# A change to a kernel

A Trainium2 kernel in raw Bass. Each change is traced through the code before it is run; then its result is given, and at the end why.

## The inputs

From the reference program:

~~~python
D_MODEL = 1024
BATCH = 1
SEQ = 1024
DEPTH = 2
CHUNK = 64
Q_BLOCK = 128
A_WIDTH = D_MODEL // 2
CONV_WIDTH = 31
B_WIDTH = D_MODEL // 2
LRU_BLOCKS = 8
LRU_BLOCK_DIM = B_WIDTH // LRU_BLOCKS
LRU_CONV_WIDTH = 4
LRU_C = 8.0
IN_WIDTH = 2 * A_WIDTH + 2 * B_WIDTH
DIFF_HEADS = D_MODEL // 128
DIFF_HEAD_DIM = 64
DIFF_V_DIM = 2 * DIFF_HEAD_DIM
QK_WIDTH = DIFF_HEADS * 2 * DIFF_HEAD_DIM
V_WIDTH = DIFF_HEADS * DIFF_V_DIM
ROPE_THETA = 10000.0
D_FF = ((8 * D_MODEL // 3 + 255) // 256) * 256
LN_EPS = 1e-5
DN_ALPHA = (2 * DEPTH) ** 0.25
DN_BETA = (8 * DEPTH) ** -0.25
N_EVEN = (DEPTH + 1) // 2
N_ODD = DEPTH // 2
NEG_INF = -1e30
DEPTH_2 = 1
N_MLSTM_HEADS = 4
MLSTM_WIDTH = D_MODEL // 2
V_HEAD_DIM = MLSTM_WIDTH // N_MLSTM_HEADS
QK_HEAD_DIM = V_HEAD_DIM // 2
QK_WIDTH_2 = N_MLSTM_HEADS * QK_HEAD_DIM
N_GATES = 4 * N_MLSTM_HEADS
CHUNK_2 = 128
N_FOURIER_GROUPS = 4
FOURIER_WIDTH = D_MODEL - MLSTM_WIDTH
FOURIER_GROUP_DIM = FOURIER_WIDTH // N_FOURIER_GROUPS
def setup_inputs(seed=0):
    out = dict(first_inputs(seed))
    for name, value in second_inputs(seed + 1).items():
        if name != "x":
            out[name + "_2"] = value
    return out
def setup_inputs(seed=0):
    import zlib
    import numpy as np
    out = dict(_drawn_inputs(seed))
    spreads = {}
    factors = {'even_cnorm_b': 3.012, 'even_b_a': 33.071, 'even_b_x': 8.0, 'odd_subln_g': 3.354}
    for name, (base, spread) in spreads.items():
        noise = np.random.default_rng([zlib.crc32(name.encode()), seed]).standard_normal(out[name].shape)
        drawn = base * np.exp(spread * noise) if base else spread * noise
        out[name] = __import__('jax').numpy.asarray(drawn.astype(out[name].dtype))
    for name, factor in factors.items():
        out[name] = (out[name] * factor).astype(out[name].dtype)
    return out
~~~

## The kernel

This version passes the check below. Parts that the changes do not touch are left out, as marked.

~~~python
import math
from contextlib import ExitStack
import numpy as np
import concourse.bass as bass
from concourse import mybir
F32 = mybir.dt.float32
F32R = mybir.dt.float32r
ACT = mybir.ActivationFunctionType
ALU = mybir.AluOpType
AX = mybir.AxisListType.X
P = 128
D = 1024
S = 1024
DB = D // P
HALF = 512
NT = S // P
# ... lines 17 to 32 left out
NEG = -1e30
MH = 4
MDK = 64
MDV = 128
# ... lines 37 to 52 left out
def program(nc, io, out, stop=99):
# ... lines 54 to 61 left out
    stage = [sb(f"stage{k}", [P, D]) for k in range(2)]
# ... lines 63 to 65 left out
    ident = sb("ident", [P, P])
# ... lines 67 to 72 left out
    ps = [ctx.enter_context(nc.psum_tensor(f"ps{k}", [P, S], F32)) for k in range(4)]
# ... lines 74 to 94 left out
    def load(sp, g, i, k):
        slot, src = (g.base + k) % 2, g.src(i, k)
        sp.wait_ge(w_split, g.base + 2 * i + k + 1)
        sp.dma_start(stage[slot][:, 0:src.shape[-1]], src).then_inc(w_landed[slot], 16)
    def load_all(sp, g, following, beside=None):
# ... lines 100 to 111 left out
    def split_hi(act, g, i, k):
        slot = (g.base + k) % 2
        act.wait_ge(w_landed[slot], 16 * ((g.base + k) // 2 + 1) + 16 * i)
        act.wait_ge(mm_done, g.base + 2 * i + k + 1)
        act.activation(whi[slot][:], stage[slot][:], ACT.Copy).then_inc(w_hi, 1)
    def split_lo(dve, g, i, k):
        slot = (g.base + k) % 2
        dve.wait_ge(w_hi, g.base + 2 * i + k + 1)
        dve.tensor_tensor(wlo[slot][:], stage[slot][:], whi[slot][:].bitcast(F32), ALU.subtract).then_inc(w_split, 1)
# ... lines 121 to 136 left out
    def pairs(eng, g, body):
        with eng.Fori(0, g.n // 2) as i:
            body(i)
# ... lines 140 to 145 left out
    plan = {}
# ... lines 147 to 165 left out
    def after(g):
        n = order.index(g)
        return order[n + 1] if n + 1 < len(order) else None
# ... lines 169 to 195 left out
    def layer_norm(name, src, nblk, gain, bias, dst, func=None, split_at=0, split=True):
        base, sbase = lns[0], ln_splits[0]
# ... lines 198 to 205 left out
        with nc.Block(no_gpsimd_drain=True) as block:
# ... lines 207 to 228 left out
            def _(dve):
                def statistics(t, par):
                    dve.wait_ge(ln_tok, base + t + 1)
                    for k in range(nsub):
                        done = dve.bn_stats(stats[:, par, k, :], ps[par][:, k * HALF:(k + 1) * HALF])
                    done.then_inc(ln_stats, 1)
                    dve.wait_ge(ln_stats, base + t + 1)
                    dve.bn_aggr(mv[:, par, :], stats[:, par, 0:nsub, :]).then_inc(ln_aggr, 1)
                def normalise(t, par):
                    dve.wait_ge(ln_sd, base + t + 1)
                    dve.reciprocal(rstd[:, par, :], sd[:, par, :]).then_inc(ln_rstd, 1)
                    dve.wait_ge(ln_rstd, base + t + 1)
                    dve.tensor_scalar(xn[:, par, :], ps[par][:, 0:nblk * P], mv[:, par, 0:1], rstd[:, par, :],
                                      ALU.subtract, ALU.mult).then_inc(ln_norm, 1)
# ... lines 243 to 252 left out
                def _(pool):
                    for t in range(NT):
                        pool.wait_ge(ln_hi, sbase + t + 1)
                        pool.tensor_tensor(xl[:, split_at:split_at + nblk, t * P:(t + 1) * P], target(t, t % 2),
                                           xh[:, split_at:split_at + nblk, t * P:(t + 1) * P].bitcast(F32),
                                           ALU.subtract).then_inc(ln_lo, 1)
# ... lines 259 to 288 left out
    def ahead(eng, g, split, rest):
        def body(i, last=False):
            for k in range(2):
                if not (last and k):
                    split(eng, g, i, k + 1)
                rest(i, k)
# ... lines 295 to 300 left out
    def product_pe(pe, g, kb, hi, lo, ready=None):
        def body(i):
            for k in range(2):
                mm_unit(pe, g, i, k, kb, hi, lo, ready)
# ... lines 305 to 307 left out
    def residual_dve(dve, g, scale, beside=None):
# ... lines 309 to 318 left out
            def _(sp):
                load_all(sp, g, after(g))
            @block.scalar
            def _(act):
                split_act(act, g)
            @block.vector
            def _(dve):
                residual_dve(dve, g, scale)
            @block.tensor
            def _(pe):
                product_pe(pe, g, kb, hi, lo)
    ffn_pairs = [0]
    def swiglu(layer):
# ... lines 332 to 342 left out
        with nc.Block(no_gpsimd_drain=True) as block:
# ... lines 344 to 355 left out
            def _(act):
                for n, (up, down, kb, base, ada_at) in enumerate(runs):
                    def body(i):
                        split_hi(act, up, i, 1)
                        act.wait_ge(mm_done, up.base + 2 * i + 3)
                        act.wait_ge(acc_free, up.base + 2 * i + 2)
                        act.activation(g_t[:], ps[up.base % 2][:], ACT.Silu).then_inc(acc_free, 1)
                        split_hi(act, up, i, 2)
                        act.wait_ge(acc_free, up.base + 2 * i + 4)
                        act.activation(hh[:, bass.ds(i, 1), :].rearrange("p a n -> p (a n)"), h_t[:], ACT.Copy).then_inc(hh_ready, 1)
# ... lines 366 to 371 left out
            def _(dve):
                for n, (up, down, kb, base, ada_at) in enumerate(runs):
                    def body(i):
# ... lines 375 to 396 left out
            def _(pe):
                for up, down, kb, base, ada_at in runs:
                    def ready(b):
                        if b == 0:
                            pe.wait_ge(h_split, base + kb - 1)
                        if b == kb - 1:
                            pe.wait_ge(h_split, base + kb)
                    product_pe(pe, up, DB, xh, xl)
                    product_pe(pe, down, kb, hh, hl, ready)
# ... lines 406 to 428 left out
    with nc.Block(no_gpsimd_drain=True) as block:
        @block.sync
        def _(sp):
            start_sync(sp)
            load_all(sp, gin0, after(gin0))
        @block.tensor
        def _(pe):
            def ready(b):
                pe.wait_ge(xl_ready, b + 1)
            product_pe(pe, gin0, DB, xh, xl, ready)
# ... lines 439 to 456 left out
        def _(dve):
# ... lines 458 to 461 left out
            with dve.Fori(0, AB) as i:
                u = gin0.base + UPB * i
                def tap(t, h, taps_n, pad, out, w, b, done):
                    dst = out[:, bass.ds(i, 1), h * HALF:(h + 1) * HALF].rearrange("p a n -> p (a n)")
                    src = pad[:, h * HALF + t:h * HALF + t + HALF]
# ... lines 467 to 503 left out
    with nc.Block(no_gpsimd_drain=True) as block:
        @block.gpsimd
        def _(pool):
            pool.memset(w_gates[:], 0.0).then_inc(wg_zero, 1)
        @block.sync
        def _(sp):
            sp.wait_ge(wg_zero, 1)
            for k, w in enumerate(("w_a", "w_x")):
                for half in range(2):
                    q = slice(half * 64, half * 64 + 64)
                    sp.dma_start(w_gates[q, k, :, q], io[w][half]).then_inc(wg_in, 16)
# ... lines 515 to 526 left out
        def _(act):
# ... lines 528 to 531 left out
            act.activation(sp_l[:, 1, :], sp_l[:, 0, :], ACT.Exp, scale=-1.0).then_inc(sp_step, 1)
            act.wait_ge(sp_step, 2)
            act.activation(sp_l[:, 2, :], sp_l[:, 1, :], ACT.Ln, bias=1.0).then_inc(sp_step, 1)
            with act.Fori(0, AB) as j:
# ... lines 536 to 540 left out
                act.activation(v_t[:], g_r[:], ACT.Tanh, scale=sp_l[:, 0, :][:, bass.ds(j, 1)]).then_inc(decays, 1)
                act.activation(a_t[:], g_r[:], ACT.Exp, scale=sp_l[:, 1, :][:, bass.ds(j, 1)]).then_inc(decays, 1)
# ... lines 543 to 548 left out
        def _(dve):
            at, n = COLS["lam"]
            dve.tensor_scalar(sp_l[:, 3, :], cols[:, at:at + n], -1.0, 0.0, ALU.mult, ALU.max).then_inc(lru_u, 1)
            dve.wait_ge(lru_u, 1)
            dve.wait_ge(sp_step, 3)
            dve.tensor_tensor(sp_l[:, 3, :], sp_l[:, 3, :], sp_l[:, 2, :], ALU.add).then_inc(lru_u, 1)
            dve.wait_ge(lru_u, 2)
            dve.tensor_scalar(sp_l[:, 0, :], sp_l[:, 3, :], LRU_C / 2, None, ALU.mult).then_inc(lru_u, 1)
            dve.tensor_scalar(sp_l[:, 1, :], sp_l[:, 3, :], -LRU_C, None, ALU.mult).then_inc(lru_u, 1)
# ... lines 558 to 560 left out
            with dve.Fori(0, AB) as j:
                r = rec[:, bass.ds(j, 1), :].rearrange("p a n -> p (a n)")
                dve.wait_ge(decays, 2 * j + 2)
                dve.scalar_tensor_tensor(a_t[:], a_t[:], 1.0, v_t[:], ALU.add, ALU.mult).then_inc(lru_v, 1)
                dve.wait_ge(lru_v, 3 * j + 1)
                dve.tensor_scalar(a_t[:], a_t[:], -1.0, 1.0, ALU.mult, ALU.add).then_inc(lru_v, 1)
                dve.tensor_scalar(v_t[:], v_t[:], 2.0 ** -100, None, ALU.max).then_inc(lru_v, 1)
                dve.tensor_tensor(r, r, g_i[:], ALU.mult).then_inc(lru_m, 1)
                dve.wait_ge(root, j + 1)
                dve.wait_ge(lru_v, 3 * j + 3)
                dve.scalar_tensor_tensor(v_t[:], a_t[:], 1.0, v_t[:], ALU.add, ALU.mult).then_inc(lru_m, 1)
                dve.wait_ge(lru_m, 4 * j + 2)
                dve.tensor_tensor(r, r, v_t[:], ALU.mult).then_inc(lru_m, 1)
                dve.wait_ge(lru_m, 4 * j + 3)
                dve.tensor_tensor_scan(v_t[:], a_t[:], r, 0.0, ALU.mult, ALU.add).then_inc(lru_m, 1)
                dve.wait_ge(lru_m, 4 * j + 4)
                dve.tensor_tensor(r, v_t[:], gel[:, bass.ds(j, 1), :].rearrange("p a n -> p (a n)"), ALU.mult).then_inc(lru_u, 1)
                dve.wait_ge(yb_hi, j + 1)
                dve.tensor_tensor(xl[:, bass.ds(j + AB, 1), :].rearrange("p a n -> p (a n)"), r,
                                  xh[:, bass.ds(j + AB, 1), :].bitcast(F32).rearrange("p a n -> p (a n)"),
                                  ALU.subtract).then_inc(yb_lo, 1)
    lru_scope.close()
    layer_norm("cnorm", conv, AB, lambda b: col("cnorm_g", b), lambda b: col("cnorm_b", b), conv, split=False)
    with nc.Block(no_gpsimd_drain=True) as block:
        @block.scalar
        def _(act):
            for j in range(AB):
                act.activation(conv[:, j, :], conv[:, j, :], ACT.Silu).then_inc(ya, 1)
                act.wait_ge(ya, j + 1)
                act.activation(xh[:, j, :], conv[:, j, :], ACT.Copy).then_inc(ya_hi, 1)
        @block.vector
        def _(dve):
            for j in range(AB):
                dve.wait_ge(ya_hi, j + 1)
                dve.tensor_tensor(xl[:, j, :], conv[:, j, :], xh[:, j, :].bitcast(F32), ALU.subtract).then_inc(ya_lo, 1)
# ... lines 596 to 605 left out
    if stop >= 5:
# ... lines 607 to 650 left out
        def head_hi(act, head, k):
# ... lines 652 to 654 left out
            act.activation(whi[slot][:], stage[slot][:], ACT.Copy).then_inc(w_hi, 1)
        def head_lo(dve, head, k):
            u, slot, _ = head.unit(k)
            dve.wait_ge(w_hi, u + 1)
            dve.tensor_tensor(wlo[slot][:], stage[slot][:], whi[slot][:].bitcast(F32), ALU.subtract).then_inc(w_split, 1)
# ... lines 660 to 685 left out
        def head_rope(dve, head, k):
            u, _, _ = head.unit(k)
            dst = (q_rot, k_rot)[k][head.par]
# ... lines 689 to 691 left out
            dve.tensor_tensor(dst[:], raw[:], cos[:], ALU.mult).then_inc(rope_a, 1)
            dve.wait_ge(swapped, 64 * head.n(2, k + 1))
            dve.tensor_tensor(swp[:], swp[:], sin[:], ALU.mult).then_inc(rope_b, 1)
            dve.wait_ge(rope_a, head.n(2, k + 1))
            dve.wait_ge(rope_b, head.n(2, k + 1))
            dve.tensor_tensor(dst[:], dst[:], swp[:], ALU.add).then_inc(rope_done, 1)
        def head_load(sp, head, k):
# ... lines 699 to 701 left out
            src = io["w_qkv"][n:n + 1] if isinstance(n, int) else io["w_qkv"][bass.ds(n, 1)]
            sp.dma_start(stage[slot][:], src.rearrange("a p n -> p (a n)")).then_inc(w_landed[slot], 16)
# ... lines 704 to 820 left out
        def dve_head(dve, head, before, project):
            nxt = head.next()
            for qt in range(NT):
# ... lines 824 to 826 left out
                for m in range(2):
                    dve.memset(pS[m][0:CHUNK_MASK, at + CHUNK_MASK:at + P], NEG).then_inc(masked, 1)
# ... lines 829 to 832 left out
                dve.tensor_scalar(nb[:, par, :], mx[:, par, :], -SCALE, None, ALU.mult).then_inc(nbs, 1)
# ... lines 834 to 842 left out
                dve.reciprocal(rden[:, par, :], den[:, par, :]).then_inc(recs, 1)
                dve.wait_ge(recs, head.n(NT, qt + 1))
                dve.tensor_scalar(e1[:, 0:w], e1[:, 0:w], rden[:, par, 1:2], lam_t[:, 4:5], ALU.mult, ALU.mult).then_inc(e1_scaled, 1)
                dve.wait_ge(e1_scaled, head.n(NT, qt + 1))
                dve.scalar_tensor_tensor(e0[par][:, 0:w], e0[par][:, 0:w], rden[:, par, 0:1], e1[:, 0:w],
                                         ALU.mult, ALU.subtract).then_inc(attn, 1)
# ... lines 849 to 854 left out
        with nc.Block(no_gpsimd_drain=True) as block:
# ... lines 856 to 882 left out
            def _(act):
                act.wait_ge(lam_mm, 1)
                act.activation(lam_t[:, 2:4], ps[3][:, 0:2], ACT.Exp).then_inc(lam_e, 1)
# ... lines 886 to 894 left out
            def _(dve):
                for n in range(2):
                    dve.tensor_tensor(lam_t[:, n:n + 1], col(f"lq{n + 1}"), col(f"lk{n + 1}"), ALU.mult).then_inc(lam_s, 1)
                dve.memset(ones[:], 1.0).then_inc(lam_s, 1)
                dve.tensor_scalar(lam_t[:, 5:6], col("subln_g"), 1.0 - LAMBDA_INIT, None, ALU.mult).then_inc(lam_s, 1)
                dve.wait_ge(lam_e, 1)
                dve.tensor_tensor(lam_t[:, 6:7], lam_t[:, 2:3], lam_t[:, 3:4], ALU.subtract).then_inc(lam_s, 1)
                dve.wait_ge(lam_s, 5)
                dve.tensor_scalar(lam_t[:, 4:5], lam_t[:, 6:7], LAMBDA_INIT, None, ALU.add).then_inc(lam_s, 1)
# ... lines 904 to 917 left out
        with nc.Block(no_gpsimd_drain=True) as block:
# ... lines 919 to 929 left out
            def _(act):
# ... lines 931 to 938 left out
                for h in range(HEADS):
# ... lines 940 to 944 left out
                    act.activation(ln_ms[:], ps[h % 2][:], ACT.Ln, bias=eps[:], scale=1.0 / P).then_inc(sub_ln, 1)
# ... lines 946 to 948 left out
                    act.activation(rs[:, h % 2, :], ln_ms[:], ACT.Exp, scale=-0.5).then_inc(sub_rs, 1)
# ... lines 950 to 953 left out
            def _(dve):
                for h in range(HEADS):
                    dve.wait_ge(sub_rs, h + 1)
                    dve.scalar_tensor_tensor(o_t[:, h, :], o_t[:, h, :], lam_t[:, 5:6], rs[:, h % 2, :], ALU.mult, ALU.mult).then_inc(sub_o, 1)
                    dve.wait_ge(sub_hi, h + 1)
                    dve.tensor_tensor(xl[:, h, :], o_t[:, h, :], xh[:, h, :].bitcast(F32), ALU.subtract).then_inc(sub_lo, 1)
        sub_scope.close()
        attn_scope.close()
        residual_product(plan["out1"], DB, xh, xl, ALPHA)
# ... lines 963 to 967 left out
    if stop >= 9:
        gb2 = sb("gb2", [P, DB])
        with nc.Block(no_gpsimd_drain=True) as block:
            @block.vector
            def _(dve):
                for first_mod in (1, 4):
                    dve.tensor_scalar(mod[:, first_mod:first_mod + 2, :], mod[:, first_mod:first_mod + 2, :], 1.0, None, ALU.add).then_inc(mod_s, 1)
                dve.wait_ge(mod_s, NMOD * DB + 2)
                at, n = COLS["b_ff2"]
                dve.tensor_tensor(gb2[:], mod[:, 5, :], cols[:, at:at + n], ALU.mult).then_inc(mod_s, 1)
        layer_norm("mod1", x, DB, lambda b: mod[:, 1, b:b + 1], lambda b: mod[:, 0, b:b + 1], None)
        mix_scope = ExitStack()
        arena = sb("arena", [P, 17 * S + 8 * MH * (MDV + 1)], at=mix_scope)
        def tile(at, n, tokens=S):
            return arena[:, at * S:(at + n) * S].rearrange("p (a n) -> p a n", n=tokens)
        qt, kt, so, vt, zt, gt = tile(0, 2), tile(2, 2), tile(4, 4), tile(8, 4), tile(12, 4), tile(16, 1)[:, 0, :]
        v1 = arena[:, 17 * S:].rearrange("p (c h d) -> p c h d", c=NT, h=MH)
        yf = zt
        k_tok = tile(8, 2, MH * MDK)
# ... lines 987 to 995 stand in the diff
        in2_out = sem("in2_out")
        with nc.Block(no_gpsimd_drain=True) as block:
            @block.sync
            def _(sp):
                load_all(sp, gin2, gdft)
            @block.tensor
            def _(pe):
                def body(i):
                    for k in range(2):
                        mm_unit(pe, gin2, i, k, DB, xh, xl)
                pairs(pe, gin2, body)
                mm_unit(pe, gin2, gin2.n // 2, 0, DB, xh, xl)
            @block.vector
            def _(dve):
                def body(i):
                    for k in range(2):
                        split_lo(dve, gin2, i, k + 1)
                pairs(dve, gin2, body)
                split_lo(dve, gin2, gin2.n // 2, 1)
            @block.scalar
            def _(act):
                def out_of(i, k, dst, func=ACT.Copy, **more):
                    act.wait_ge(mm_done, gin2.base + 2 * i + k + 3)
                    act.activation(dst, ps[(gin2.base + k) % 2][:], func, **more).then_inc(acc_free, 1)
                places = ([(zt[:, b, :], ACT.Copy, {}) for b in range(4)]
                          + [(qt[:, b, :], ACT.Copy, dict(scale=MDK ** -0.5)) for b in range(2)]
# ... lines 1022 to 1025 left out
                for n, (dst, func, more) in enumerate(places):
# ... lines 1027 to 1032 left out
        ytk = [arena[:, 17 * S + (1 + k) * HALF:17 * S + (2 + k) * HALF] for k in range(2)]
        xhv, xlv = [t[:].rearrange("p a (b n) -> p (a b) n", n=HALF) for t in (xh, xl)]
        with nc.Block(no_gpsimd_drain=True) as block:
            @block.sync
            def _(sp):
                sp.dma_start(cs, io["dft_channel"]).then_inc(cs_in, 16)
            @block.tensor
            def _(pe):
                pe.wait_ge(cs_in, 16)
                for n in range(NT):
                    if n >= 2:
                        pe.wait_ge(ch_lo, 2 * n - 2)
                    for g in range(4):
                        done = pe.matmul(ps[n % 2][:, g * 2 * P:(g + 1) * 2 * P], zt[:, g, n * P:(n + 1) * P], cs, start=True, stop=True)
                    done.then_inc(ch_mm, 1)
            @block.scalar
            def _(act):
                for n in range(NT):
                    act.wait_ge(ch_mm, n + 1)
                    part = ps[n % 2][:].rearrange("p (g e c) -> p g e c", g=4, e=2)
                    for e in range(2):
                        act.activation(xhv[:, NT * e + n, :].rearrange("p (g c) -> p g c", g=4), part[:, :, e, :], ACT.Copy).then_inc(ch_hi, 1)
            @block.vector
            def _(dve):
                for n in range(NT):
                    part = ps[n % 2][:].rearrange("p (g e c) -> p g e c", g=4, e=2)
                    dve.wait_ge(ch_hi, 2 * n + 2)
                    for e in range(2):
                        dve.tensor_tensor(xlv[:, NT * e + n, :].rearrange("p (g c) -> p g c", g=4), part[:, :, e, :],
                                          xhv[:, NT * e + n, :].bitcast(F32).rearrange("p (g c) -> p g c", g=4), ALU.subtract).then_inc(ch_lo, 1)
# ... lines 1063 to 1069 stand in the diff
                    pe.wait_ge(acc_free, gdft.base + 2 * t + 4)
                    if t >= 2:
                        pe.wait_ge(yf_out, t - 1)
                    for g in range(4):
                        done = pe.transpose(ps[2 + t % 2][:, g * P:(g + 1) * P], ytk[t % 2][:, g * P:(g + 1) * P], ident[:])
                    done.then_inc(y_tr, 1)
                for t in range(NT):
                    for k in range(2):
                        u = gdft.base + 2 * t + k
                        slot = u % 2
# ... lines 1080 to 1082 left out
                        for b in range(DB):
                            for wt, xt in ((whi, xhv), (whi, xlv), (wlo, xhv)):
                                done = pe.matmul(ps[t % 2][:, 0:HALF], wt[slot][:, b * P:(b + 1) * P], xt[:, NT * k + b, :],
                                                 start=k == 0 and b == 0 and wt is whi and xt is xhv,
                                                 stop=k == 1 and b == DB - 1 and wt is wlo)
                        done.then_inc(mm_done, 1)
                    if t:
                        transposes(t - 1)
                transposes(NT - 1)
            @block.scalar
            def _(act):
                def out_of(t):
                    act.wait_ge(y_tr, t + 1)
# ... lines 1096 to 1102 stand in the diff
                    for h in range(2):
                        q = slice(h * 2 * P, (h + 1) * 2 * P)
                        act.activation(ytk[t % 2][:, q], ps[t % 2][:, q], ACT.Copy).then_inc(acc_free, 1)
                    if t:
                        out_of(t - 1)
# ... lines 1108 to 1117 stand in the diff
            @block.tensor
            def _(pe):
                for n in range(6):
                    src = vt[:, n, :] if n < 4 else kt[:, n - 4, :]
                    if n >= 2:
                        pe.wait_ge(kv_out, n - 1)
                    for c in range(NT):
                        done = pe.transpose(ps[n % 2][:, c * P:(c + 1) * P], src[:, c * P:(c + 1) * P], ident[:])
                    done.then_inc(kv_tr, 1)
            @block.scalar
            def _(act):
                for n in range(6):
                    act.wait_ge(kv_tr, n + 1)
                    if n == 4:
                        act.wait_ge(kv_tr, 4)
                    dst = v1[:, :, n, 0:MDV] if n < 4 else k_tok[:, :, (n - 4) * P:(n - 3) * P]
                    act.activation(dst, ps[n % 2][:].rearrange("p (c d) -> p c d", c=NT), ACT.Copy).then_inc(kv_out, 1)
                act.activation(xh[:, MH:2 * MH, :], yf, ACT.Copy).then_inc(yf_hi, 1)
            @block.vector
            def _(dve):
                dve.memset(v1[:, :, :, MDV:MDV + 1], 1.0).then_inc(ones_col, 1)
                dve.wait_ge(yf_hi, 1)
                dve.tensor_tensor(xl[:, MH:2 * MH, :], yf, xh[:, MH:2 * MH, :].bitcast(F32), ALU.subtract).then_inc(yf_lo, 1)
# ... lines 1141 to 1144 left out
        colt = sb("colt", [P, 3, NT, 2, MH], at=mix_scope)
        decay = sb("decay", [P, MH, NT], at=mix_scope)
        gs, ga, sl, row_tr, row_out, dec_mm = [sem(n) for n in ("gs", "ga", "sl", "row_tr", "row_out", "dec_mm")]
        DIRS = (slice(0, 32), slice(32, 64))
        def chunks(t):
            return t.rearrange("p (c n) -> p c n", c=NT)
        def over(t):
            return t.rearrange("p (c o) -> p c o", o=1).to_broadcast([64, NT, P])
        with nc.Block(no_gpsimd_drain=True) as block:
            @block.scalar
            def _(act):
                act.activation(lf, gt[64:128, :], ACT.Abs).then_inc(ga, 1)
                act.wait_ge(ga, 1)
                act.activation(lf, lf, ACT.Exp, scale=-1.0).then_inc(ga, 1)
# ... lines 1159 to 1161 left out
                act.activation(wk, wk, ACT.Exp).then_inc(ga, 1)
                act.activation(wint, wint, ACT.Exp).then_inc(ga, 1)
                act.activation(lf, lf, ACT.Exp, scale=-1.0).then_inc(ga, 1)
                act.activation(dec, dec, ACT.Exp).then_inc(ga, 1)
                for n in range(3):
                    act.wait_ge(row_tr, n + 1)
                    part = ps[n][:, 0:HALF].rearrange("p (c e r) -> p c e r", c=NT, e=2)[:, :, :, 0:MH]
                    act.activation(colt[:, n], part, ACT.Copy).then_inc(row_out, 1)
                act.wait_ge(dec_mm, 1)
                for e in range(2):
                    f = slice(e * 64, (e + 1) * 64)
                    act.activation(decay[f].rearrange("p h c -> p (h c)"), ps[3][f, e * MH * NT:(e + 1) * MH * NT], ACT.Copy).then_inc(row_out, 1)
            @block.vector
            def _(dve):
# ... lines 1176 to 1213 left out
                step(dve.tensor_tensor(chunks(wint), over(m_in), chunks(mt), ALU.subtract), False)
                step(dve.tensor_tensor(lf, bb, mt, ALU.add), False)
                assert n[0] == 17, n
            @block.tensor
            def _(pe):
                pe.wait_ge(ga, 7)
                for n, src in enumerate((a_r, wk, lf)):
                    for c in range(NT):
                        done = pe.transpose(ps[n][:, c * 64:(c + 1) * 64], src[:, c * P:(c + 1) * P], ident[0:64, 0:64])
                    done.then_inc(row_tr, 1)
                for e in range(2):
                    for h in range(MH):
                        r = 32 * e + h
                        done = pe.matmul(ps[3][:, (e * MH + h) * NT:(e * MH + h + 1) * NT], ident[0:64, r:r + 1].to_broadcast([64, P]), dec,
# ... lines 1228 to 1230 left out
        spare = arena[:, 14 * S + 7 * (MDV + 1):15 * S]
        den_t = spare[:, 0:16].rearrange("p (e c) -> p e c", e=2)
# ... lines 1233 to 1235 left out
        (m_sc, m_bc, m_bcu, m_sel, m_w, m_kw, m_u, m_chain, m_pt, m_num, m_den, m_rden, m_hh, m_stat, m_mv, m_sd, m_rs, m_hn,
         m_tr, m_y, m_hi, m_lo) = [sem("m_" + n) for n in ("sc", "bc", "bcu", "sel", "w", "kw", "u", "chain", "pt", "num", "den",
                                                           "rden", "hh", "stat", "mv", "sd", "rs", "hn", "tr", "y", "hi", "lo")]
        W1 = MDV + 1
        PER_BANK = HALF // W1
        BANKS = [ps[2][:, 0:HALF], ps[2][:, HALF:S], ps[3][:, 0:HALF]]
        BANK_CHUNKS = [(b * PER_BANK, min((b + 1) * PER_BANK, NT)) for b in range(3)]
        CHAIN = NT - 1
        def place(c):
# ... lines 1245 to 1253 stand in the diff
                        pe.wait_ge(m_pt, 2 * h)
                    for c in range(NT):
# ... lines 1256 to 1271 stand in the diff
                    for c in range(NT):
# ... lines 1273 to 1328 stand in the diff
                        for e in range(2):
                            f = slice(e * 64, (e + 1) * 64)
                            c, to = (n, n + 1) if e == 0 else (NT - 1 - n, NT - 2 - n)
                            if n == 0:
                                dve.tensor_copy(state(e, to), place(c)[f]).then_inc(m_chain, 1)
                            else:
                                dve.wait_ge(m_chain, done - 1)
# ... lines 1336 to 1367 stand in the diff
                    done.then_inc(m_stat, 1)
                    dve.wait_ge(m_stat, 2 * h + 2)
# ... lines 1370 to 1385 stand in the diff
        def gated_dve(dve, g, gate, bias=None):
            base = scaled_n[0]
            scaled_n[0] += g.n if bias else 0
            def rest(i, k):
                j = 2 * i + k
                blk = x[:, bass.ds(j, 1), :].rearrange("p a n -> p (a n)")
                if bias:
                    dve.tensor_scalar(blk, blk, ALPHA_2, bias(j), ALU.mult, ALU.add).then_inc(scaled, 1)
                    dve.wait_ge(scaled, base + j + 1)
# ... lines 1395 to 1401 stand in the diff
                load_all(sp, gout2, after(gout2))
            @block.scalar
            def _(act):
                split_act(act, gout2)
            @block.vector
            def _(dve):
                gated_dve(dve, gout2, 2, lambda j: 0.0)
            @block.tensor
            def _(pe):
                product_pe(pe, gout2, DB, xh, xl)
    if stop >= 10:
# ... lines 1413 to 1420 left out
        ff_runs = [(plan[f"ff1_{n}"], plan[f"ff2_{n}"], lo_b, hi_b) for n, (lo_b, hi_b) in enumerate(GROUPS_FF2)]
        with nc.Block(no_gpsimd_drain=True) as block:
            @block.sync
            def _(sp):
                for up, down, lo_b, hi_b in ff_runs:
                    load_all(sp, up, down)
                    load_all(sp, down, after(down))
# ... lines 1428 to 1450 left out
            def _(dve):
                for n, (up, down, lo_b, hi_b) in enumerate(ff_runs):
                    def rest(i, k):
                        j = 2 * i + k
                        dve.wait_ge(acc_free, up.base + j + 3)
                        dve.tensor_tensor(s_t[:, k, :], r_t[:], r_t[:], ALU.mult).then_inc(sq_ready, 1)
                        dve.wait_ge(s_hi, j + (lo_b + 1))
                        dve.tensor_tensor(hl2[:, bass.ds(j, 1), :].rearrange("p a n -> p (a n)"), s_t[:, k, :],
                                          hh2[:, bass.ds(j, 1), :].bitcast(F32).rearrange("p a n -> p (a n)"), ALU.subtract).then_inc(s_lo, 1)
# ... lines 1460 to 1466 left out
        def _(sp):
            for b in range(DB):
                sp.dma_start(out[:, b, :], x[:, b, :]).then_inc(stored, 16)
            sp.wait_ge(stored, 16 * DB)
# ... lines 1471 to 1545 left out
def kernel(**inputs):
# ... lines 1547 to 1550 left out
    io = {n: nc.dram_tensor(f"in_{n}", v.shape, mybir.dt.from_np(v.dtype), kind="ExternalInput").ap() for n, v in arrays.items()}
# ... lines 1552 to 1555 left out
~~~

## The check

Each version is built for the chip and then run in the instruction-level simulator with its race detector on. The run must end, and the outputs must be finite and agree with the reference within bounds. A version can fail by a data race, a semaphore race, a deadlock, NaN or inf, wrong values, a read of memory that it has not written, or a refusal by the build. The simulator fills memory that was never written with NaN and refuses most reads of bytes that still belong to an earlier tile. The race detector takes semaphore waits and drains, with what follows from them, as order. Queue order serves between TensorE's matmuls and transposes, except in the row-tile case below; on another engine it does not order a compute instruction's write after an earlier compute instruction's read, whatever the distance. It also counts as data races, when nothing orders them, two engines on one PSUM bank and 32-partition quadrant, reads included; two matmuls from different row tiles of one tiling mode into one bank and quadrant; and two Pool instructions in which different Q7 cores both read or both write the same 16 partitions, the cores being counted from each operand's start partition. A wait on an engine's compute instruction covers its earlier compute instructions. Most reads of SBUF or PSUM bytes last written under another tensor's name are refused, padding included.

## Change 1, to the kernel above

~~~diff
--- before.py
+++ after.py
@@ -987,9 +987,10 @@
         lf, bb, a_r, mt, wk, wint = [arena[0:64, n * S:(n + 1) * S] for n in (10, 11, 12, 13, 14, 15)]
         keep, lift = wk, wint
         gates_t = gt[0:64, :]
-        w_dir = [tile(10, 1)[:, 0, :], tile(11, 1)[:, 0, :]]
         kw = arena[:, 12 * S:13 * S].rearrange("p (c e d) -> p c e d", c=NT, e=2)
         h_tok = arena[:, 12 * S:13 * S].rearrange("p (c d) -> p c d", c=NT)
+        def w_dirs(h):
+            return (tile(10, 1)[:, 0, :], tile(11, 1)[:, 0, :]) if h % 2 else (stage[0][:], stage[1][:])
         cst = arena[:, 14 * S:14 * S + 7 * (MDV + 1)].rearrange("p (c d) -> p c d", c=7)
         qs = gt
         gin2, gdft = plan["in2"], plan["dft"]
@@ -1063,7 +1064,7 @@
         with nc.Block(no_gpsimd_drain=True) as block:
             @block.sync
             def _(sp):
-                load_all(sp, gdft, after(gdft))
+                load_all(sp, gdft, None)
             @block.tensor
             def _(pe):
                 def transposes(t):
@@ -1096,7 +1097,8 @@
                     act.activation(yf[:, :, t * P:(t + 1) * P], ps[2 + t % 2][:, 0:HALF].rearrange("p (g c) -> p g c", g=4), ACT.Copy).then_inc(yf_out, 1)
                 for t in range(NT):
                     split_hi(act, gdft, t, 1)
-                    split_hi(act, gdft, t, 2)
+                    if t + 1 < NT:
+                        split_hi(act, gdft, t, 2)
                     act.wait_ge(mm_done, gdft.base + 2 * t + 4)
                     if t >= 2:
                         act.wait_ge(y_tr, t - 1)
@@ -1108,10 +1110,10 @@
                 out_of(NT - 1)
             @block.vector
             def _(dve):
-                def body(i):
+                with dve.Fori(0, NT - 1) as i:
                     for k in range(2):
                         split_lo(dve, gdft, i, k + 1)
-                pairs(dve, gdft, body)
+                split_lo(dve, gdft, NT - 1, 1)
         dft_scope.close()
         kv_tr, kv_out, yf_hi, yf_lo = [sem(n) for n in ("kv_tr", "kv_out", "yf_hi", "yf_lo")]
         with nc.Block(no_gpsimd_drain=True) as block:
@@ -1245,9 +1247,51 @@
             return BANKS[c // PER_BANK][:, (c % PER_BANK) * W1:(c % PER_BANK + 1) * W1]
         def state(e, c):
             return cst[e * 64:(e + 1) * 64, c - 1 if e == 0 else c, :]
+        gout2 = plan["out2"]
         with nc.Block(no_gpsimd_drain=True) as block:
+            @block.sync
+            def _(sp):
+                sp.wait_ge(m_stat, 2 * (MH - 2) + 1)
+                for k in range(2):
+                    load(sp, gout2, 0, k)
             @block.tensor
             def _(pe):
+                def spread(h, e, src):
+                    r = 32 * e + h
+                    for k in range(2):
+                        q = slice(k * HALF, (k + 1) * HALF)
+                        done = pe.matmul(ps[1][:, q], ident[0:64, r:r + 1].to_broadcast([64, P]), src[:, q], start=True, stop=True)
+                    done.then_inc(m_bc, 1)
+                def stabilisers(h, e):
+                    if h or e:
+                        pe.wait_ge(m_bcu, 4 * h + e)
+                    spread(h, e, mt)
+                def state_weights(h, e):
+                    pe.wait_ge(m_bcu, 4 * h + 2 + e)
+                    if h and e == 0:
+                        pe.wait_ge(m_y, h)
+                    spread(h, e, wint)
+                def numerators(h, e):
+                    pe.wait_ge(m_chain, 2 * CHAIN * (h + 1))
+                    pe.wait_ge(m_pt, 2 * h + e + 1)
+                    pe.wait_ge(m_bcu, 4 * h + 3 + e)
+                    if e:
+                        pe.wait_ge(m_hh, 6 * h + 3)
+                    for c in range(NT):
+                        t = slice(c * P, (c + 1) * P)
+                        stateless = c == (0 if e == 0 else NT - 1)
+                        done = pe.matmul(place(c), w_dirs(h)[e][:, t], v1[:, c, h, :], start=True, stop=stateless)
+                        if not stateless:
+                            done = pe.matmul(place(c), qs[e * 64:(e + 1) * 64, t], state(e, c), start=False, stop=True)
+                    done.then_inc(m_num, 1)
+                def output(h):
+                    pe.wait_ge(m_hn, h + 1)
+                    pe.wait_ge(m_bcu, min(4 * h + 6, 4 * MH))
+                    for c in range(NT):
+                        done = pe.transpose(ps[1][:, c * P:(c + 1) * P], h_tok[:, c, :], ident[:])
+                    done.then_inc(m_tr, 1)
+                for e in range(2):
+                    stabilisers(0, e)
                 for h in range(MH):
                     hb = slice((h % 2) * 64, (h % 2) * 64 + 64)
                     if h:
@@ -1256,16 +1300,8 @@
                         t = slice(c * P, (c + 1) * P)
                         done = pe.matmul(ps[0][:, t], kt[hb, h // 2, t], qt[hb, h // 2, t], start=True, stop=True)
                     done.then_inc(m_sc, 1)
-                    for n, (src, e) in enumerate(((mt, 0), (mt, 1), (wint, 0), (wint, 1))):
-                        if n:
-                            pe.wait_ge(m_bcu, 4 * h + n)
-                        elif h:
-                            pe.wait_ge(m_y, h)
-                        r = 32 * e + h
-                        for k in range(2):
-                            q = slice(k * HALF, (k + 1) * HALF)
-                            done = pe.matmul(ps[1][:, q], ident[0:64, r:r + 1].to_broadcast([64, P]), src[:, q], start=True, stop=True)
-                        done.then_inc(m_bc, 1)
+                    if h:
+                        output(h - 1)
                     pe.wait_ge(m_kw, 2 * h + 2)
                     if h:
                         pe.wait_ge(m_hh, 6 * h)
@@ -1273,56 +1309,50 @@
                         done = pe.matmul(place(c), kw[:, c, :, :].rearrange("p e d -> p (e d)"), v1[:, c, h, :], start=True, stop=True)
                     done.then_inc(m_u, 1)
                     for e in range(2):
-                        pe.wait_ge(m_chain, 2 * CHAIN * (h + 1))
-                        pe.wait_ge(m_pt, 2 * h + e + 1)
-                        pe.wait_ge(m_bcu, 4 * h + 3 + e)
-                        if e:
-                            pe.wait_ge(m_hh, 6 * h + 3)
-                        for c in range(NT):
-                            t = slice(c * P, (c + 1) * P)
-                            stateless = c == (0 if e == 0 else NT - 1)
-                            done = pe.matmul(place(c), w_dir[e][:, t], v1[:, c, h, :], start=True, stop=stateless)
-                            if not stateless:
-                                done = pe.matmul(place(c), qs[e * 64:(e + 1) * 64, t], state(e, c), start=False, stop=True)
-                        done.then_inc(m_num, 1)
-                    pe.wait_ge(m_hn, h + 1)
-                    pe.wait_ge(m_bcu, 4 * h + 4)
-                    for c in range(NT):
-                        done = pe.transpose(ps[1][:, c * P:(c + 1) * P], h_tok[:, c, :], ident[:])
-                    done.then_inc(m_tr, 1)
+                        state_weights(h, e)
+                    for e in range(2):
+                        if h + 1 < MH:
+                            stabilisers(h + 1, e)
+                        numerators(h, e)
+                output(MH - 1)
             @block.gpsimd
             def _(pool):
                 for h in range(MH):
-                    for e in range(2):
+                    for e, w in enumerate(w_dirs(h)):
                         pool.wait_ge(m_bcu, 4 * h + e + 1)
-                        pool.affine_select(out=chunks(w_dir[e]), in_=chunks(w_dir[e]), compare_op=ALU.is_ge, fill=-NEG, base=0,
+                        pool.affine_select(out=chunks(w), in_=chunks(w), compare_op=ALU.is_ge, fill=-NEG, base=0,
                                            pattern=[[0, NT], [1 - 2 * e, P]], channel_multiplier=2 * e - 1).then_inc(m_sel, 1)
             @block.scalar
             def _(act):
+                def weights(h):
+                    for e, w in enumerate(w_dirs(h)):
+                        act.wait_ge(m_sel, 2 * h + e + 1)
+                        act.activation(w, w, ACT.Exp, scale=-1.0).then_inc(m_w, 1)
+                weights(0)
                 for h in range(MH):
-                    for e in range(2):
-                        act.wait_ge(m_sel, 2 * h + e + 1)
-                        act.activation(w_dir[e], w_dir[e], ACT.Exp, scale=-1.0).then_inc(m_w, 1)
+                    if h + 1 < MH:
+                        weights(h + 1)
                     act.wait_ge(m_mv, h + 1)
                     act.activation(hrs, hmv[:, :, 1], ACT.Sqrt, bias=eps[:]).then_inc(m_sd, 1)
+                    if h == MH - 1:
+                        split_hi(act, gout2, 0, 0)
                     act.wait_ge(m_y, h + 1)
                     act.activation(xh[:, h, :], so[:, h, :], ACT.Copy).then_inc(m_hi, 1)
             @block.vector
             def _(dve):
-                for h in range(MH):
-                    hb = slice((h % 2) * 64, (h % 2) * 64 + 64)
-                    if h:
-                        dve.wait_ge(m_num, 2 * h)
-                        dve.wait_ge(m_tr, h)
+                def exponents(h, e):
+                    dve.wait_ge(m_bc, 4 * h + e + 1)
+                    dve.tensor_tensor(chunks(w_dirs(h)[e]), chunks(ps[1][:]), colt[:, 0, :, e, h:h + 1].to_broadcast([P, NT, P]),
+                                      ALU.subtract).then_inc(m_bcu, 1)
+                def weighted_keys(h):
                     for e in range(2):
-                        dve.wait_ge(m_bc, 4 * h + e + 1)
-                        dve.tensor_tensor(chunks(w_dir[e]), chunks(ps[1][:]), colt[:, 0, :, e, h:h + 1].to_broadcast([P, NT, P]),
-                                          ALU.subtract).then_inc(m_bcu, 1)
                         dve.tensor_tensor(kw[:, :, e, :], k_tok[:, :, h * MDK:(h + 1) * MDK],
                                           colt[:, 1, :, e, h:h + 1].to_broadcast([P, NT, MDK]), ALU.mult).then_inc(m_kw, 1)
-                    for e in range(2):
-                        dve.wait_ge(m_bc, 4 * h + e + 3)
-                        dve.tensor_tensor(qs[e * 64:(e + 1) * 64, :], qt[hb, h // 2, :], ps[1][hb, :], ALU.mult).then_inc(m_bcu, 1)
+                def state_queries(h, e):
+                    hb = slice((h % 2) * 64, (h % 2) * 64 + 64)
+                    dve.wait_ge(m_bc, 4 * h + e + 3)
+                    dve.tensor_tensor(qs[e * 64:(e + 1) * 64, :], qt[hb, h // 2, :], ps[1][hb, :], ALU.mult).then_inc(m_bcu, 1)
+                def states(h):
                     dve.wait_ge(m_u, h + 1)
                     done = 2 * CHAIN * h
                     for n in range(CHAIN):
@@ -1336,32 +1366,34 @@
                                 dve.scalar_tensor_tensor(state(e, to), state(e, c), decay[f, h, c:c + 1], place(c)[f],
                                                          ALU.mult, ALU.add).then_inc(m_chain, 1)
                             done += 1
-                    for e in range(2):
+                def weighted_scores(h):
+                    for e, w in enumerate(w_dirs(h)):
                         dve.wait_ge(m_w, 2 * h + e + 1)
                         if e == 0:
                             dve.wait_ge(m_sc, h + 1)
-                        dve.tensor_tensor(w_dir[e], ps[0][:], w_dir[e], ALU.mult).then_inc(m_pt, 1)
-                    for e in range(2):
-                        dve.wait_ge(m_num, 2 * h + e + 1)
-                        for b, (c0, c1) in enumerate(BANK_CHUNKS):
-                            part = BANKS[b][:, 0:(c1 - c0) * W1].rearrange("p (c d) -> p c d", d=W1)
-                            dve.tensor_tensor(den_t[:, e, c0:c1].rearrange("p (c o) -> p c o", o=1), part[:, :, MDV:W1],
-                                              colt[:, 2, c0:c1, e, h:h + 1], ALU.max).then_inc(m_den, 1)
-                        for b, (c0, c1) in enumerate(BANK_CHUNKS):
-                            part = BANKS[b][:, 0:(c1 - c0) * W1].rearrange("p (c d) -> p c d", d=W1)
-                            d = den_t[:, e, c0:c1].rearrange("p (c o) -> p c o", o=1)
-                            dve.wait_ge(m_den, 12 * h + 6 * e + b + 1)
-                            dve.scalar_tensor_tensor(d, part[:, :, MDV:W1], -1.0, d, ALU.mult, ALU.max).then_inc(m_den, 1)
-                        dve.wait_ge(m_den, 12 * h + 6 * e + 6)
-                        dve.reciprocal(den_t[:, e, :], den_t[:, e, :]).then_inc(m_rden, 1)
-                        dve.wait_ge(m_rden, 2 * h + e + 1)
-                        for b, (c0, c1) in enumerate(BANK_CHUNKS):
-                            part = BANKS[b][:, 0:(c1 - c0) * W1].rearrange("p (c d) -> p c d", d=W1)[:, :, 0:MDV]
-                            r = den_t[:, e, c0:c1].rearrange("p (c o) -> p c o", o=1).to_broadcast([P, c1 - c0, MDV])
-                            dst = h_tok if e == 0 else chunks(w_dir[0])
-                            dve.tensor_tensor(dst[:, c0:c1, :], part, r, ALU.mult).then_inc(m_hh, 1)
+                        dve.tensor_tensor(w, ps[0][:], w, ALU.mult).then_inc(m_pt, 1)
+                def quotient(h, e):
+                    dve.wait_ge(m_num, 2 * h + e + 1)
+                    for b, (c0, c1) in enumerate(BANK_CHUNKS):
+                        part = BANKS[b][:, 0:(c1 - c0) * W1].rearrange("p (c d) -> p c d", d=W1)
+                        dve.tensor_tensor(den_t[:, e, c0:c1].rearrange("p (c o) -> p c o", o=1), part[:, :, MDV:W1],
+                                          colt[:, 2, c0:c1, e, h:h + 1], ALU.max).then_inc(m_den, 1)
+                    for b, (c0, c1) in enumerate(BANK_CHUNKS):
+                        part = BANKS[b][:, 0:(c1 - c0) * W1].rearrange("p (c d) -> p c d", d=W1)
+                        d = den_t[:, e, c0:c1].rearrange("p (c o) -> p c o", o=1)
+                        dve.wait_ge(m_den, 12 * h + 6 * e + b + 1)
+                        dve.scalar_tensor_tensor(d, part[:, :, MDV:W1], -1.0, d, ALU.mult, ALU.max).then_inc(m_den, 1)
+                    dve.wait_ge(m_den, 12 * h + 6 * e + 6)
+                    dve.reciprocal(den_t[:, e, :], den_t[:, e, :]).then_inc(m_rden, 1)
+                    dve.wait_ge(m_rden, 2 * h + e + 1)
+                    for b, (c0, c1) in enumerate(BANK_CHUNKS):
+                        part = BANKS[b][:, 0:(c1 - c0) * W1].rearrange("p (c d) -> p c d", d=W1)[:, :, 0:MDV]
+                        r = den_t[:, e, c0:c1].rearrange("p (c o) -> p c o", o=1).to_broadcast([P, c1 - c0, MDV])
+                        dst = h_tok if e == 0 else chunks(w_dirs(h)[0])
+                        dve.tensor_tensor(dst[:, c0:c1, :], part, r, ALU.mult).then_inc(m_hh, 1)
+                def statistics(h):
                     dve.wait_ge(m_hh, 6 * h + 6)
-                    dve.tensor_tensor(h_tok, h_tok, chunks(w_dir[0]), ALU.add).then_inc(m_stat, 1)
+                    dve.tensor_tensor(h_tok, h_tok, chunks(w_dirs(h)[0]), ALU.add).then_inc(m_stat, 1)
                     dve.wait_ge(m_stat, 2 * h + 1)
                     for c in range(NT):
                         done = dve.bn_stats(hst[:, c, :], h_tok[:, c, :])
@@ -1370,16 +1402,44 @@
                     for c in range(NT):
                         done = dve.bn_aggr(hmv[:, c, :], hst[:, c, :])
                     done.then_inc(m_mv, 1)
+                def normalise(h):
                     dve.wait_ge(m_sd, h + 1)
                     dve.reciprocal(hrs, hrs).then_inc(m_rs, 1)
                     dve.wait_ge(m_rs, h + 1)
                     for c in range(NT):
                         done = dve.tensor_scalar(h_tok[:, c, :], h_tok[:, c, :], hmv[:, c, 0:1], hrs[:, c:c + 1], ALU.subtract, ALU.mult)
                     done.then_inc(m_hn, 1)
+                def output(h):
                     dve.wait_ge(m_tr, h + 1)
                     dve.scalar_tensor_tensor(so[:, h, :], ps[1][:], col("mnorm", h), so[:, h, :], ALU.mult, ALU.mult).then_inc(m_y, 1)
+                def low(h):
                     dve.wait_ge(m_hi, h + 1)
                     dve.tensor_tensor(xl[:, h, :], so[:, h, :], xh[:, h, :].bitcast(F32), ALU.subtract).then_inc(m_lo, 1)
+                exponents(0, 0)
+                exponents(0, 1)
+                for h in range(MH):
+                    if h:
+                        normalise(h - 1)
+                    weighted_scores(h)
+                    if h:
+                        dve.wait_ge(m_tr, h)
+                    weighted_keys(h)
+                    if h:
+                        output(h - 1)
+                    states(h)
+                    state_queries(h, 0)
+                    if h:
+                        low(h - 1)
+                    state_queries(h, 1)
+                    for e in range(2):
+                        if h + 1 < MH:
+                            exponents(h + 1, e)
+                        quotient(h, e)
+                    statistics(h)
+                normalise(MH - 1)
+                split_lo(dve, gout2, 0, 0)
+                output(MH - 1)
+                low(MH - 1)
         mix_scope.close()
         scaled = sem("scaled")
         scaled_n = [0]
@@ -1395,7 +1455,6 @@
                 dve.wait_ge(mm_done, g.base + j + 3)
                 dve.scalar_tensor_tensor(blk, ps[(g.base + k) % 2][:], mod[:, gate, bass.ds(j, 1)], blk, ALU.mult, ALU.add).then_inc(acc_free, 1)
             ahead(dve, g, split_lo, rest)
-        gout2 = plan["out2"]
         with nc.Block(no_gpsimd_drain=True) as block:
             @block.sync
             def _(sp):
~~~

### Trace

1. Hunks in order.
- `w_dir` becomes `w_dirs(h)`: `stage[0]`/`stage[1]` for h = 0, 2, and arena columns 10S and 11S for h = 1, 3.
- DFT sync: `load_all(sp, gdft, None)` drops the prefetch of the next group.
- DFT scalar: `split_hi(act, gdft, t, 2)` is skipped at t = 7.
- DFT vector: `Fori(0, 7)` with two splits each, then one split; semaphores `w_hi`, `w_split`.
- mLSTM block, sync and PE: new sync loads of out2 units 0 and 1; PE code split into `spread`, `stabilisers`, `state_weights`, `numerators`, `output`, on ps[0] to ps[3].
- Pool and Act: use `w_dirs`; Act runs one head ahead and does `split_hi(act, gout2, 0, 0)`.
- DVE: reordered helpers, output work of head h-1 delayed into head h, and `split_lo(dve, gout2, 0, 0)`.
- `gout2` is defined earlier.

2. DFT splits. Old body: units 1 to 16 relative to gdft.base, unit 16 being the next group's unit 0. New loop: i = 0 gives 1, 2; i = 3 gives 7, 8; i = 6 gives 13, 14; then `split_lo(dve, gdft, NT - 1, 1)` gives 15. Act: t = 0 gives 1, 2; t = 6 gives 13, 14; t = 7 gives 15. Both sides drop exactly unit 16, and `u = gdft.base + 2 * t + k` needs only 0 to 15. The body of `load_all` is left out, but `after` can return None, so None is a value it already receives.

3. Can the moved out2 loads pass their waits? `load` waits `w_split >= base + k + 1` for unit base + k, whose slot was used by unit base + k - 2. A result is waited for at `mm_done >= gin2.base + 2 * i + k + 3`, so `mm_done` starts two ahead. By the same reading `w_split` starts two ahead; the initial increments are left out. After unit base - 1, `w_split` is base + 2, which meets both base + 1 and base + 2. `split_hi(act, gout2, 0, 0)` needs `mm_done >= base + 1`, met after the DFT. The `w_landed` threshold depends on the unit number alone, so moving the load does not alter it. `gated_dve` goes through `ahead`, which splits from k + 1, so it relies on unit 0 being split already; Act and DVE now do that here.

4. Does the DMA overwrite stage while head 2 still uses it? `sp.wait_ge(m_stat, 2 * (MH - 2) + 1)` is 5. `m_stat` goes 1, 2 for head 0, 3, 4 for head 1, and 5 at head 2's add, the last reader of stage[0]. Stage[1]'s last reader is `numerators(2, 1)`; DVE waits `m_num >= 6` in `quotient(2, 1)` before that add. Pool and Act uses come before DVE's `m_w` wait. Head 3 writes arena 10 and 11. Closed by the count of 5.

5. PE and DVE handshakes, heads 0 and 1.
- PE: stab(0,0) bc 1; stab(0,1) waits bcu 1, bc 2; scores sc 1; waits kw 2; u 1; sw(0,0) waits bcu 2, bc 3; sw(0,1) waits bcu 3, bc 4; stab(1,0) waits bcu 4, bc 5; num(0,0) waits chain 14, pt 1, bcu 3; stab(1,1) waits bcu 5, bc 6; num(0,1) waits pt 2, bcu 4, hh 3.
- DVE: exp gives bcu 1, 2; scores pt 1, 2; kw 1, 2; states after u 1; sq bcu 3, 4; exp(1,0) bcu 5; quotient(0,0) after num 1; exp(1,1) bcu 6; quotient(0,1) after num 2.
- Each wait is met by something earlier on the other engine. Act does weights(0), weights(1) (sel 4, after bcu 6), then mv 1.
- Head 1: DVE normalise(0) after sd 1 gives hn 1; weighted scores need w 3 and sc 2, and PE's scores(1) need pt 2. PE output(0) waits hn 1 and bcu 6, tr 1; DVE writes keys, kw 4; output(0) gives y 1; PE u 2 after kw 4 and hh 6; sw(1,0) waits bcu 6 and y 1. Act raises hi 1 after y 1, so `low(0)` between the two `state_queries` ends.

6. Middle and last trips. Head 2: Act reached weights(2) in its h = 1 trip, after hi 1; it needs bcu 9 and 10, raised by exp(2, e) in DVE's h = 1 trip. Head 3: PE output(2) waits min(14, 16) = 14, which is exp(3,1). No stabilisers follow; sw(3,1) is bc 16, sq(3,1) is bcu 16, and output(3) waits hn 4 and bcu 16. Act: mv 4, sd 4, split_hi, then y 4. DVE: normalise(3), split_lo after that split_hi, output(3) after tr 4, low(3) after hi 4. SP's loads depend only on head 2 and the DFT. No cycle.

7. PSUM. ps[0]: scores(h) wait `m_pt >= 2h`, after the last DVE read. ps[1]: stab(h+1,0) waits bcu 4h+4 (sq(h,1) has read), stab(h+1,1) waits exp(h+1,0), output(h) waits exp(h+1,1), sw(h+1,0) waits `m_y`, sw(h+1,1) waits sq(h+1,0). ps[2]/ps[3]: states matmuls wait `m_hh >= 6h`; num(h,0) waits the chain; num(h,1) waits hh 6h+3. Scores alternate row tiles 0 and 64 by head, yet the `m_pt` wait follows DVE's `m_sc` wait, so they never overlap. Spreads all use rows 0 to 63. In `numerators` the 64-row state product differs from one e to the other, with `m_hh` between.

8. Could DVE overwrite bytes that DVE itself still reads? exp(2,0) writes stage[0], read by head 0's add: DVE waits `m_stat` 1 after that add. exp(3,0) is the same with head 1's add. exp(2,1) on stage[1] follows num 2. kw shares column 12S with h_tok: `weighted_keys(h)` follows `dve.wait_ge(m_tr, h)`, which follows hn, so normalise's reads, writes and PE's transposes are finished. quotient(h,0) overwrites kw after u h+1, PE's last read of it. Closed.

9. Statistics buffers now outlive the head. hmv is read by normalise(h-1) and rewritten by bn_aggr(h): hn, PE, `m_tr` wait come between. hrs is rewritten by Act after mv h+1, later than the same wait. hst is rewritten by bn_stats(h) after mv, Act and sd of head h-1. den_t rows of head h-1 are covered by the hh 6h wait in statistics. qs and cst are rewritten after DVE has waited num 2h, which PE raises after its last reads.

10. Are mt and wint intact until head 3? mt is 13S, wint 15S. kw/h_tok is 12S, cst is 14S to 14S+903, spare ends at 15S, and the weights are 10S, 11S or stage. Nothing overlaps. The old lf and bb were last read in the gates block, by `row_tr` transposes whose results Act awaits.

11. New operand legality. stage is [128, 1024], the size of S. The SBUF access is legal for Pool, Act, DVE and the matmul's stationary side. exp writes all 1024 columns under stage's own name before Pool reads them. stage's dtype default is left out; it is subtracted against `bitcast(F32)` data. No space is added.

12. wlo and whi writes for out2 unit 0: Act's `mm_done >= base + 1` covers the matmuls of unit base - 2, and DVE's `w_hi` wait follows it. Unit 1's DMA may outlive the block, but its destination is outside `mix_scope`, and its reader waits `w_landed`.

13. No fault is left. The riskiest new access is the out2 DMA into stage after head 2, closed by the `m_stat` count of 5; next is ps[1] reuse by `output(h)`, closed by `min(4 * h + 6, 4 * MH)`. The remaining doubt is the left-out `load_all` and `order`. The forecast is that it passes.

Verdict before the run: it passes the check (chance of passing: 88 in 100).

### Result

The version passed the check.

## Why change 1 passed

A near version deadlocked:

~~~text
DeadlockException: Deadlock detected!
simulate(): machine quiescent with 8 timeline(s) still parked — deadlock:
  Core 0: DVE waits for ACT, ACT waits for DVE.
  The program has branches, so an instruction said to be still to come may never run.
  Core 0: DVE is stuck at I-12238 (TensorTensor, kernel.py:120): w_hi (Sem102) is 225 and must be >= 226. ACT I-11798 (Activation, kernel.py:116) would add 1, but comes 1 instruction after I-11797, where ACT is stuck; 19 more instructions would add to it.
[cut]
~~~

From that version to this one:

~~~diff
--- before.py
+++ after.py
@@ -1335,7 +1335,7 @@
                     act.wait_ge(m_mv, h + 1)
                     act.activation(hrs, hmv[:, :, 1], ACT.Sqrt, bias=eps[:]).then_inc(m_sd, 1)
-                    act.wait_ge(m_y, h + 1)
                     if h == MH - 1:
                         split_hi(act, gout2, 0, 0)
+                    act.wait_ge(m_y, h + 1)
                     act.activation(xh[:, h, :], so[:, h, :], ACT.Copy).then_inc(m_hi, 1)
             @block.vector
~~~

The fragile place is the last head, where unit 0 of `gout2` is split between `normalise(MH - 1)` and `output(MH - 1)`. DVE issues `split_lo(dve, gout2, 0, 0)`, which waits for `w_hi`. Only afterwards does `output(MH - 1)` raise `m_y` to 4. Act must therefore run `split_hi(act, gout2, 0, 0)` before `act.wait_ge(m_y, h + 1)`, and the printed order does so, behind only `m_mv`, the landed load and `mm_done`.

The near version differs only in placing that `m_y` wait above the `if h == MH - 1:` block. Its message fits. DVE is parked at I-12238, the subtraction of `split_lo`, with `w_hi` 225 and 226 needed. Act's I-11798 would add the 1 but stands one instruction behind I-11797, where Act is stuck. That parked instruction is very likely held by the `m_y` wait, whose fourth increment comes after DVE's split. The threshold `g.base + 2 * i + k + 1` puts `gout2.base` at 225.

The deciding rule comes from the code and the message: each engine's queue stops at an unmet wait, so Act's `w_hi` increment must not stand behind a wait that DVE meets only after needing that increment.

On a chip. No chip run of this version is shown, and a pass in the simulator leaves that open.

The trace in hindsight. The forecast was right. Step 6 decided it: "Act: mv 4, sd 4, split_hi, then y 4", with DVE's `split_lo` after that `split_hi` and before `output(3)`. This is the order the near version breaks.

Step 10 is false in "The old lf and bb were last read in the gates block, by `row_tr` transposes": the transposes take `(a_r, wk, lf)`, and `bb` is last read by DVE in `step(dve.tensor_tensor(lf, bb, mt, ALU.add), False)`. That read is earlier, so the conclusion stands.

Step 2 (`load_all` with None) and step 3 (starting counts of `w_split`) rested on left-out lines; the pass settles both for the simulator. Step 13 names the stage reload and `ps[1]` as riskiest, though the near run failed at the `m_y` wait.

To carry over. When the next product's first weight split is moved into another block's tail, list both engines' queues around it, and check that no wait ahead of the producer's split is met only by work that the consumer issues after its own half.
